# A change to a kernel

A Trainium2 kernel in Tile. Each change is traced through the code before it is run; then its result is given, and at the end why.

## The inputs

From the reference program:

~~~python
D_MODEL = 2048
BATCH = 1
SEQ = 256
DEPTH = 2
CHUNK = 64
Q_BLOCK = 128
HEAD_DIM = 128
N_HEADS = D_MODEL // HEAD_DIM
N_FOX = N_HEADS // 2
N_SB = N_HEADS - N_FOX
N_DSA = N_HEADS
IDX_HEADS = 16
IDX_DIM = 64
TOPK_MAX = 256
D_FF = 4 * D_MODEL
ROPE_THETA = 10000.0
EPS = 1e-6
MIX_WIDTH = N_HEADS * HEAD_DIM
N_EVEN = (DEPTH + 1) // 2
N_ODD = DEPTH // 2
EVEN_SPLITS = [N_FOX * HEAD_DIM, 2 * N_FOX * HEAD_DIM, 3 * N_FOX * HEAD_DIM,
               3 * N_FOX * HEAD_DIM + N_FOX,
               3 * N_FOX * HEAD_DIM + N_FOX + N_SB * HEAD_DIM,
               3 * N_FOX * HEAD_DIM + N_FOX + 2 * N_SB * HEAD_DIM]
EVEN_WIDTH = 3 * N_FOX * HEAD_DIM + N_FOX + 3 * N_SB * HEAD_DIM
ODD_SPLITS = [N_DSA * HEAD_DIM, N_DSA * HEAD_DIM + HEAD_DIM, N_DSA * HEAD_DIM + 2 * HEAD_DIM,
              N_DSA * HEAD_DIM + 2 * HEAD_DIM + IDX_HEADS * IDX_DIM,
              N_DSA * HEAD_DIM + 2 * HEAD_DIM + IDX_HEADS * IDX_DIM + IDX_DIM]
def setup_inputs(seed: int = 0) -> dict:
    key = jax.random.key(seed)
    ks = jax.random.split(key, 16)
    f32 = jnp.float32
    x = jax.random.normal(ks[0], (BATCH, SEQ, D_MODEL), f32)
    c = jax.random.normal(ks[1], (BATCH, D_MODEL), f32)
    offset = jax.random.randint(ks[2], (BATCH, 1), 0, 4096, dtype=jnp.int32)
    positions = (offset + jnp.arange(SEQ, dtype=jnp.int32)[None, :]).astype(jnp.int32)
    ada_w = jax.random.normal(ks[3], (DEPTH, D_MODEL, 6 * D_MODEL), f32) * (0.5 * D_MODEL ** -0.5)
    ada_b = jax.random.normal(ks[4], (DEPTH, 6 * D_MODEL), f32) * 0.02
    norm_g = 1.0 + 0.1 * jax.random.normal(ks[5], (DEPTH, 4, D_MODEL), f32)
    mix_w_out = jax.random.normal(ks[6], (DEPTH, MIX_WIDTH, D_MODEL), f32) * (MIX_WIDTH ** -0.5)
    even_w_in = jax.random.normal(ks[7], (N_EVEN, D_MODEL, EVEN_WIDTH), f32) * (D_MODEL ** -0.5)
    even_b_forget = 3.0 + 0.5 * jax.random.normal(ks[8], (N_EVEN, N_FOX), f32)
    odd_w_in = jax.random.normal(ks[9], (N_ODD, D_MODEL, ODD_WIDTH), f32) * (D_MODEL ** -0.5)
    ff_w1 = jax.random.normal(ks[10], (DEPTH, D_MODEL, D_FF), f32) * (D_MODEL ** -0.5)
    ff_w2 = jax.random.normal(ks[11], (DEPTH, D_FF, D_MODEL), f32) * (D_FF ** -0.5)
    return {"x": x, "c": c, "positions": positions, "ada_w": ada_w, "ada_b": ada_b,
            "norm_g": norm_g, "mix_w_out": mix_w_out, "even_w_in": even_w_in,
            "even_b_forget": even_b_forget, "odd_w_in": odd_w_in,
            "ff_w1": ff_w1, "ff_w2": ff_w2}
def setup_inputs(seed=0):
    import zlib
    import numpy as np
    out = dict(_drawn_inputs(seed))
    spreads = {}
    factors = {}
    for name, (base, spread) in spreads.items():
        noise = np.random.default_rng([zlib.crc32(name.encode()), seed]).standard_normal(out[name].shape)
        drawn = base * np.exp(spread * noise) if base else spread * noise
        out[name] = __import__('jax').numpy.asarray(drawn.astype(out[name].dtype))
    for name, factor in factors.items():
        out[name] = (out[name] * factor).astype(out[name].dtype)
    return out
~~~

## The kernel

This version passes the check below. Parts that the changes do not touch are left out, as marked.

~~~python
from collections import deque
import concourse.bass as bass
import concourse.tile as tile
from concourse import mybir
from concourse.masks import make_identity
F32 = mybir.dt.float32
F32R = mybir.dt.float32r
BF16 = mybir.dt.bfloat16
I32 = mybir.dt.int32
AF = mybir.ActivationFunctionType
ALU = mybir.AluOpType
AX = mybir.AxisListType
PSUM = bass.MemoryType.PSUM
P = 128
D = 2048
KC = D // P
S = 256
NT = S // P
HD = 128
EPS = 1e-6
SCALE = HD ** -0.5
# ... lines 22 to 25 left out
OUT_COLS = ((0, 512), (512, 512), (1024, 512), (1536, 256), (1792, 256))
NACT = 5
# ... lines 28 to 31 left out
AHEAD = 3
class Strip:
    def __init__(self, w, r0, c0, width, mode, src, evac, **kw):
        self.w, self.r0, self.c0, self.width = w, r0, c0, width
        self.mode, self.src, self.evac = mode, src, evac
        self.on_slot = kw.get("on_slot")
        self.after = kw.get("after")
        self.ada = kw.get("ada", 0.0)
        self.adv = kw.get("adv", 0)
        self.kper = 4 if width == 256 else 2
        self.ps = None
        self.need = None
        self.fresh = kw.get("fresh", False)
# ... lines 45 to 50 stand in the diff
    def __init__(self, f, *args):
        self.bank = self.tile = None
        self.started = False
        self.gen = f(self, *args)
def body(tc, x, c, positions, ada_w, ada_b, norm_g, mix_w_out, even_w_in,
         even_b_forget, odd_w_in, ff_w1, ff_w2, inv64, inv32, out):
    nc = tc.nc
    from contextlib import ExitStack
    ctx = ExitStack()
    with ctx:
        cp = ctx.enter_context(tc.tile_pool(name="persist", bufs=1))
        wrp = ctx.enter_context(tc.tile_pool(name="wraw", bufs=3))
        wsp = ctx.enter_context(tc.tile_pool(name="wsplit", bufs=4))
        adp = ctx.enter_context(tc.tile_pool(name="ada", bufs=3))
        acp = ctx.enter_context(tc.tile_pool(name="adacc", bufs=2))
        rp = ctx.enter_context(tc.tile_pool(name="ring", bufs=2))
        sp = ctx.enter_context(tc.tile_pool(name="small", bufs=2))
        pp = ctx.enter_context(tc.tile_pool(name="psum", bufs=1, space=PSUM))
        ctx.enter_context(tc.manual_schedule())
        def ring():
            return rp.tile([P, 512], F32, name="ring", tag="ring")
        free = [pp.tile([P, 512], F32, name=f"bank{i}") for i in range(8)]
        held = [0]
        def aux():
            free.append(free.pop(0))
            return free[-1]
        def take_bank():
            held[0] += 1
            return free.pop(0)
        def give_bank(a):
            held[0] -= 1
            free.append(a)
        def take(me):
            while held[0] >= HELD or len(free) < 2:
# ... lines 85 to 89 left out
        HEADS = cp.tile([P, NACT * 384], F32, name="HEADS")
        heads = [HEADS[:, i * 384:(i + 1) * 384] for i in range(NACT)]
        head_rows = cp.tile([P, NACT, 6], F32, name="head_rows")
        slots = [None] * NACT
# ... lines 94 to 100 stand in the diff
            return QK[:, i * 1024:(i + 1) * 1024].rearrange("p (h s) -> p h s", s=S)
        ident = cp.tile([P, P], F32, name="ident")
        ones = cp.tile([P, P], F32, name="ones")
        SH = cp.tile([P, 1152], F32, name="SH")
        utri, ntri, nones = SH[:, 0:P], SH[:, P:2 * P], SH[:, 2 * P:3 * P]
        KT1, KIT, IDX = SH[:, 0:S], SH[:, 512:768], SH[:, 768:1152]
        V1 = SH[:, 256:512].rearrange("p (t d) -> p t d", d=HD)
        CS = cp.tile([P, KC], F32, name="CS")
        MV = cp.tile([P, 4, 2, KC], F32, name="MV")
        NGT = cp.tile([P, P], F32, name="NGT")
        ST = cp.tile([P, 3, NT, len(OUT_COLS)], F32, name="ST")
        SX = cp.tile([P, NT, 4], F32, name="SX")
        SQ = cp.tile([P, NT], F32, name="SQ")
        RS = cp.tile([P, 2, NT], F32, name="RS")
        DG = cp.tile([P, NT, P], F32, name="DG")
        JUNKA = cp.tile([P, 512], BF16, name="JUNKA")
        JUNKV = cp.tile([P, 512], BF16, name="JUNKV")
        C64 = cp.tile([P, NT, 64], F32, name="C64")
        S64 = cp.tile([P, NT, 64], F32, name="S64")
        C32, S32 = C64[:, :, 0::2], S64[:, :, 0::2]
        BQ = cp.tile([P, 16], F32, name="BQ")
        BF, QM, mhalf = BQ[:, 0:8], BQ[:, 8:12], BQ[:, 12:12 + NT]
        FH = cp.tile([P, NT, 8], F32R, name="FH")
        FN = cp.tile([P, NT, 8], F32, name="FN")
        WI = cp.tile([P, NT, 16], F32, name="WI")
# ... lines 126 to 136 left out
        def ada_load(i):
# ... lines 138 to 141 left out
            c0 = sec * D + hf * 1024
            src = ada_w[l, :, c0:c0 + 1024].rearrange("(j p) n -> p j n", p=P)
            t = adp.tile([P, 1024], F32, name="adat", tag="adat")
            nc.sync.dma_start(t, src[:, j, :])
            ada_tiles[i] = t
        def ada_init(jb):
# ... lines 148 to 150 left out
            c0 = sec * D + hf * 1024
            acc = acp.tile([P, 1024], F32, name="acc", tag="acc")
            nc.gpsimd.memset(acc, 0.0)
            nc.gpsimd.dma_start(acc[0:1, :], ada_b[l:l + 1, c0:c0 + 1024])
            ada_acc[jb] = acc
        def ada_gain(l, sec):
            r = l * 4 + (1 if sec == 2 else 3)
            nc.gpsimd.dma_start(GG, norm_g.rearrange("l i d -> (l i) d")[r:r + 1, :].to_broadcast([P, D]))
        def ada_gate(jb):
            hf, acc = jobs[jb][2], ada_acc[jb]
            for n in range(2):
                ps = aux()
# ... lines 163 to 165 left out
        def attention_gate(l):
            jb = 4 if l == 0 else 16
            while ada_pos[0] < (jb + 2) * KC:
                ada_step()
# ... lines 170 to 178 stand in the diff
                if hf == 0:
                    ada_gain(l, sec)
                ada_gate(jb)
                return
            for n in range(2):
                r = ring()
# ... lines 185 to 187 left out
            def added():
                ps = free.pop(0)
                nc.tensor.matmul(ps[:, 0:32], SEL, SQR, start=True, stop=True)
                unsettled.append(lambda: settle(ps))
            def settle(ps):
                m = SQR.rearrange("p (k c) -> p k c", c=4)
                nc.vector.tensor_tensor(m, ps[:, 0:32].rearrange("p (k c) -> p k c", c=4),
                                        QM.unsqueeze(1).to_broadcast([P, 8, 4]), ALU.mult)
                free.append(ps)
                half = 0 if sec in (0, 1) else 1
                mv = MV[:, l * 2 + half]
                ks = slice(hf * 8, hf * 8 + 8)
                if sec in (1, 4):
                    r = (l * 4 + (0 if sec == 1 else 2)) * KC + hf * 8
                    nc.vector.tensor_reduce(mv[:, 0, ks], m, AX.X, ALU.add)
                    nc.vector.scalar_tensor_tensor(mv[:, 0, ks], mv[:, 0, ks], 1.0, NGT[:, r:r + 8],
# ... lines 204 to 213 left out
        def ada_step():
# ... lines 215 to 227 left out
            if j == 4 and i + KC < ada_limit[0]:
# ... lines 229 to 237 left out
        def ada_ensure(jb):
            while jb not in ada_done:
                ada_step()
            ada_settle(True)
# ... lines 242 to 248 stand in the diff
        SW = ada_w[0, :, 0:2 * D].rearrange("(j p) (s n) -> j p s n", p=P, s=2)
        def part_of(i):
            return next(p for p in range(5) if i < PART_L[p + 1])
        def part_init(p):
            if p > 4:
                return
            acc = acp.tile([P, 1024], F32, name="acc", tag="acc")
# ... lines 256 to 261 left out
            else:
                nc.gpsimd.dma_start(acc[0:1].rearrange("p (s n) -> p s n", s=2),
                                    SB[:, :, PART_K[p][0] * P:PART_K[p][1] * P])
                q_acc[p] = acc
        def part_load(i):
# ... lines 267 to 269 left out
            cs = slice(PART_K[p][0] * P, PART_K[p][1] * P)
# ... lines 271 to 288 left out
        def part_steps(to):
            while q_pos[0] < min(to, PART_L[5]):
                part_step()
# ... lines 292 to 298 left out
        def part_finish(p):
# ... lines 300 to 303 left out
            free.append(ps)
            if p > 0:
                part_init(p + 2)
        def rsqrt_mean(dst, ss):
            n = ss.shape[-1]
            m = sp.tile([P, NT], F32, name="ms", tag="ms")[:, 0:n]
            nc.vector.tensor_scalar(m, ss, 1.0 / D, EPS, ALU.mult, ALU.add)
            nc.gpsimd.tensor_tensor(dst, m, mhalf[:, 0:n], ALU.pow)
        def square_sum(src, dst):
            nc.scalar.activation(JUNKA[:, 0:src.shape[-1]], src, AF.Square, accum_out=dst)
        def transpose(dst, src):
            n = src.shape[0]
            nc.tensor.transpose(dst, src, ident[0:n, 0:n])
        def out_cols(n):
            c0, w = OUT_COLS[n]
            return slice(c0, c0 + w), w
        def out_stats(t, n):
            cs, w = out_cols(n)
            square_sum(Y[:, t, cs], ST[:, 1, t, n:n + 1])
            nc.vector.scalar_tensor_tensor(JUNKV[:, 0:w], X[:, t, cs], 2.0 / D, Y[:, t, cs], ALU.mult, ALU.mult,
                                           accum_out=ST[:, 2, t, n:n + 1])
# ... lines 325 to 339 stand in the diff
                src = ps[i][:, i * S:(i + 1) * S]
                if fast and i == 1:
                    nc.vector.tensor_scalar(tmp[:, i * S:(i + 1) * S], src, gs, sh, ALU.mult, ALU.add)
                else:
                    nc.scalar.activation(tmp[:, i * S:(i + 1) * S], src, AF.Identity, scale=gs, bias=sh)
            ch = slice(2 * k2, 2 * k2 + 2)
# ... lines 346 to 351 stand in the diff
                                           ALU.mult, ALU.add)
        def x_sums(n):
            for t in range(NT):
                square_sum(X[:, t, n * 512:(n + 1) * 512], SX[:, t, n:n + 1])
        def rstd_out(t, n=1):
            red = sp.tile([P, NT], F32, name="red", tag="red", bufs=1)[:, 0:n]
            nc.vector.tensor_reduce(red, ST[:, 0, t:t + n], AX.X, ALU.add)
            rsqrt_mean(RS[:, 0, t:t + n], red)
        def x_square(j):
            if j == 0:
                sx = sp.tile([P, NT], F32, name="sx", tag="sx", bufs=1)
                nc.vector.tensor_reduce(sx, SX, AX.X, ALU.add)
                nc.vector.tensor_scalar(SQ, sx, 1.0 / D, EPS, ALU.mult, ALU.add)
        def rstd_next():
            red = sp.tile([P, 3, NT], F32, name="red3", tag="red3", bufs=1)
            nc.vector.tensor_reduce(red[:, 1:3], ST[:, 1:3], AX.X, ALU.add)
            nc.vector.tensor_scalar_mul(red[:, 1], red[:, 1], 1.0 / D)
            q = sp.tile([P, NT], F32, name="sq", tag="sq", bufs=1)
# ... lines 370 to 379 left out
        def advance():
# ... lines 381 to 388 left out
            for i in range(NACT):
                if slots[i] is not None:
# ... lines 391 to 394 left out
        def busy():
            return bool(pending) or any(g is not None for g in slots)
# ... lines 397 to 399 left out
        posts = deque()
        def post():
            if posts:
                g, after = posts[0]
                try:
                    next(g)
                except StopIteration:
                    posts.popleft()
                    if after:
                        after()
        def drain():
            while busy():
# ... lines 412 to 417 stand in the diff
        def softmax_pv(me, h, v0, v1, e2=0, e5=0):
            L = me.tile
            mx, sm, rc = me.rows[:, 0:2], me.rows[:, 2:4], me.rows[:, 4:6]
# ... lines 421 to 427 left out
            nc.scalar.activation(L[:, 0:128], L[:, 0:128], AF.Copy, scale=rc[:, 0:1])
            nc.scalar.activation(L[:, 128:384], L[:, 128:384], AF.Copy, scale=rc[:, 1:2])
# ... lines 430 to 436 left out
            nc.scalar.activation(L, ps[:, 0:384], AF.Copy)
            for _ in range(e5):
                yield
            nc.tensor.matmul(ps[:, 0:S], v0, L[:, 0:S], start=True, stop=False)
            nc.tensor.matmul(ps[:, P:S], v1, L[:, S:384], start=False, stop=True)
# ... lines 442 to 444 left out
        def qk_natural(A, q, k):
            nc.tensor.matmul(A[:, 0:P], q[:, 0:P], k[:, 0:P], start=True, stop=False, skip_group_check=True)
# ... lines 447 to 460 stand in the diff
            give(me)
            nc.gpsimd.affine_select(diag_blocks(L), diag_blocks(L), [[0, 2], [-1, P]], ALU.is_ge, NEG,
# ... lines 463 to 465 left out
        def sb_head(me, h, q, k):
            yield from take(me)
            A, T = me.bank, me.tile
            nc.tensor.matmul(A[:, 0:S], k[:, 0:P], q, start=True, stop=True)
            nc.tensor.matmul(A[:, S:384], k[:, P:S], q[:, P:S], start=False, stop=True, skip_group_check=True)
            me.started = True
            yield
            nc.scalar.activation(T, A[:, 0:384], AF.Abs)
# ... lines 474 to 477 left out
            nc.vector.scalar_tensor_tensor(T, A[:, 0:384], 0.0, T, ALU.max, ALU.add)
            nc.gpsimd.affine_select(diag_blocks(T), diag_blocks(T), [[0, 2], [1, P]], ALU.is_gt, 0.0,
                                    base=0, channel_multiplier=-1)
            nc.tensor.matmul(A[:, 0:384], ntri, T, start=False, stop=True, skip_group_check=True)
            nc.tensor.matmul(A[:, P:S], nones, T[:, S:384], start=False, stop=True, skip_group_check=True)
            yield
            nc.scalar.activation(T, A[:, 0:384], AF.Exp)
# ... lines 485 to 500 left out
        def rope(dst, src, n, half, cosb, sinb):
# ... lines 502 to 504 left out
            sb = sinb.unsqueeze(1).to_broadcast([P, n, half])
            tmp = ring()[:, 0:n * 2 * half].rearrange("p (h two d) -> p h two d", two=2, d=half)
# ... lines 507 to 533 left out
        def release(st):
            if st.ps:
                free.extend(st.ps)
            st.ps = None
        def mm_slot(st, ks, wh, wl, tiles=range(NT)):
            w = st.width
            if st.ps is None:
                n = 4 if st.mode == "wide" else 2
                while len(free) < n + 1 and posts:
                    post()
                st.ps = [free.pop(0) for _ in range(n)]
# ... lines 545 to 552 stand in the diff
                        o = st.ps[t][:, 0:w]
                        nc.tensor.matmul(o, src[:, k, 0, ts], wh[:, i, 0:w], start=first and i == 0, stop=False)
                        nc.tensor.matmul(o, src[:, k, 0, ts], wl[:, i, 0:w], start=False, stop=False)
                        nc.tensor.matmul(o, src[:, k, 1, ts], wh[:, i, 0:w], start=False,
                                         stop=last and i == len(ks) - 1)
            elif st.mode == "wide":
                for b in range(w // P):
                    o = st.ps[b]
                    bs = slice(b * P, (b + 1) * P)
                    for i, k in enumerate(ks):
                        nc.tensor.matmul(o, wh[:, i, bs], src[:, k].rearrange("p a s -> p (a s)"),
                                         start=first and i == 0, stop=False)
                        nc.tensor.matmul(o[:, S:], wl[:, i, bs], src[:, k, 0, :], start=False,
                                         stop=last and i == len(ks) - 1)
            else:
                for b in range(w // P):
                    o = st.ps[b // 2][:, (b % 2) * S:(b % 2 + 1) * S]
                    bs = slice(b * P, (b + 1) * P)
                    for i, k in enumerate(ks):
                        nc.tensor.matmul(o, wh[:, i, bs], src[:, k, 0, :], start=first and i == 0 and b % 2 == 0,
                                         stop=False, skip_group_check=True)
                        nc.tensor.matmul(o, wh[:, i, bs], src[:, k, 1, :], start=False, stop=False,
                                         skip_group_check=True)
                        nc.tensor.matmul(o, wl[:, i, bs], src[:, k, 0, :], start=False,
                                         stop=last and i == len(ks) - 1, skip_group_check=True)
            if 0 in tiles:
                st.done += len(ks)
        plan = []
        def add(st):
            for q in range(KC // (2 * st.kper)):
                plan.append((st, q))
        def add_dual(a, b):
            plan.extend([(a, 0), (a, 1), (a, 2), (b, 0), (b, 1), (b, 2), (a, 3), (b, 3)])
        def next_ht(phase):
            def f(j):
                if 2 + j < 8:
                    ht_pair(2 + j, phase)
# ... lines 590 to 596 left out
        FU, FS = WI[:, :, 0:8], IDX[:, 0:32].rearrange("p (t h) -> p t h", h=16)
        def sp_v0(off, n, last):
            def f(st):
                for t in range(NT):
# ... lines 601 to 606 stand in the diff
                        nc.vector.tensor_tensor(FU[:, t], st.ps[t][:, n:n + 8], BF, ALU.add)
            return f
        def ev_v0(off, n, last):
            def f(st):
                for t in range(NT):
                    y = Y[:, t, off:off + n]
                    nc.vector.tensor_tensor(y, st.ps[t][:, 0:n], y, ALU.add)
                yield
                if last:
                    u = sp.tile([P, NT, 8], F32, name="u", bufs=1)
                    a = sp.tile([P, NT, 8], F32, name="a", bufs=1)
                    for t in range(NT):
                        nc.vector.tensor_tensor(u[:, t], st.ps[t][:, n:n + 8], FU[:, t], ALU.add)
                    st.release()
                    yield
                    nc.scalar.activation(a, u, AF.Abs)
                    nc.scalar.activation(a, a, AF.Exp, scale=-1.0)
                    yield
# ... lines 625 to 632 stand in the diff
                    nc.tensor.matmul(ps[:, 0:8], utri, LOGF[:, 0], start=True, stop=True)
                    nc.tensor.matmul(ps[:, 8:16], ones, LOGF[:, 0], start=True, stop=False)
                    nc.tensor.matmul(ps[:, 8:16], utri, LOGF[:, 1], start=False, stop=True)
                    nc.vector.tensor_copy(FN.rearrange("p t h -> p (t h)"), ps[:, 0:16])
# ... lines 637 to 651 stand in the diff
            def f(st):
                t = qk_tile(i)
                for c in range(2):
                    nc.scalar.activation(t[:, 2 * c:2 * c + 2, :].rearrange("p a b -> p (a b)"), st.ps[c],
                                         AF.Copy, scale=scale)
            return f
        def sp_q(i, scale):
            def f(st):
                (ev_q if st.done == st.spill_at[0] else ev_q_more)(i, scale)(st)
            return f
        def ev_q_more(i, scale):
            def f(st):
                t = qk_tile(i)
                for c in range(2):
                    tc = t[:, 2 * c:2 * c + 2, :].rearrange("p a b -> p (a b)")
                    nc.vector.scalar_tensor_tensor(tc, st.ps[c], scale, tc, ALU.mult, ALU.add)
            return f
        readers = []
        def all_started(tasks):
            while not all(g.started for g in tasks):
                advance()
        def after_k(head, hs, i):
            def f():
# ... lines 675 to 703 stand in the diff
        def ev_out(n):
            cs, w = out_cols(n)
            def late():
                for t in range(NT):
                    y = Y[:, t, cs]
                    nc.vector.tensor_tensor(y, y, GG[:, cs], ALU.mult)
                    out_stats(t, n)
                    yield
            def f(st):
                for t in range(NT):
                    y, ps = Y[:, t, cs], st.ps[t][:, 0:w]
                    square_sum(ps, ST[:, 0, t, n:n + 1])
                    if not gate_on[0]:
                        nc.scalar.activation(y, ps, AF.Copy)
                    else:
                        nc.vector.tensor_tensor(y, ps, GG[:, cs], ALU.mult)
                        if st.flush and t == 1:
                            rstd_out(0, NT)
                        out_stats(t, n)
                if not gate_on[0]:
                    gated.append(late())
                yield
            return f
        def junction(phase, need, limit):
            def f():
# ... lines 729 to 732 left out
                ada_ahead(limit * KC)
                rstd_next()
                diag_rstd()
                ht_pair(0, phase, True)
                ht_pair(1, phase)
                for t in range(NT):
# ... lines 739 to 745 stand in the diff
                ada_gain(l, 2)
            def gate():
                attention_gate(l)
                gate_on[0] = True
                posts.extend((g, None) for g in gated)
# ... lines 751 to 759 left out
            sts[1].on_slot = settle
            if l == 0:
                sts[2].on_slot = lambda j: gain() if j == GJ - 2 else gate() if j == GJ else None
            add_dual(sts[0], sts[1])
            for st in sts[2:]:
                add(st)
            sts[-1].flush = True
            sts[-1].on_slot = x_square
            sts[-1].after = junction(phase, *((5, 18) if l == 0 else (17, 20)))
        out_proj(0, 1, RA0, 1)
        def ev_w1(g):
            def f(st):
                both = []
                for i in range(2):
                    a = ring().rearrange("p (b s) -> p b s", s=S)
                    for b in range(2):
                        ps = st.ps[2 * i + b]
                        nc.scalar.activation(a[:, b], ps[:, S:], AF.Copy)
# ... lines 778 to 785 stand in the diff
                    nc.scalar.activation(OT[:, ch, 0, :], a, AF.Copy)
                    nc.vector.tensor_sub(OT[:, ch, 1, :], a, OT[:, ch, 0, :])
            return f
        def ev_w2(l, q, n):
            def f(st):
                cs, w = out_cols(n) if q == 3 else (slice(n * 512, (n + 1) * 512), 512)
                for t in range(NT):
                    y, ps = Y[:, t, cs], st.ps[t][:, 0:w]
                    if q == 0:
                        nc.scalar.activation(y, ps, AF.Copy)
                    elif q < 3:
                        nc.vector.tensor_tensor(y, ps, y, ALU.add)
                    else:
                        whole = ring()[:, 0:w]
                        nc.vector.tensor_tensor(whole, ps, y, ALU.add)
                        square_sum(whole, ST[:, 0, t, n:n + 1])
                        nc.vector.tensor_tensor(y, whole, GG[:, cs], ALU.mult)
                        if st.flush and l == 0 and t == 1:
                            rstd_out(0, NT)
                        if st.flush and l == 1:
                            rstd_out(t)
                            for c0 in range(0, D, 512):
                                x_update(t, c0, 512)
                                nc.sync.dma_start(out[0, t * P:(t + 1) * P, c0:c0 + 512], X[:, t, c0:c0 + 512])
                        if l == 0:
                            out_stats(t, n)
                    yield
            return f
        def mlp(l, phase, ada, after):
            for q in range(4):
                for g in range(4):
                    add(Strip(ff_w1[l], 0, q * 2048 + g * 512, 512, "wide", HT, ev_w1(g), ada=ada,
# ... lines 818 to 824 stand in the diff
                    if l == 0 and q == 3 and n == len(cols) - 1:
                        st.on_slot = x_square
                    if q == 3:
# ... lines 828 to 833 left out
        def qit(pr):
            return QIT[:, pr // 4, (pr % 4) * S:(pr % 4 + 1) * S]
        def tr_pair(dst, a, b, scale=1.0):
            ps = aux()
            transpose(ps[:, 0:P], a)
            transpose(ps[:, P:S], b)
            nc.scalar.activation(dst, ps[:, 0:S], AF.Copy, scale=scale)
# ... lines 841 to 959 left out
        ps = aux()
        transpose(ps[:, 0:KC], cj)
        nc.scalar.activation(CS, ps[:, 0:KC], AF.Silu)
        ps = aux()
        transpose(ps[:, 0:P], ng)
        nc.vector.tensor_copy(NGT, ps[:, 0:P])
        nc.gpsimd.dma_start(BF, even_b_forget[0:1, :].to_broadcast([P, 8]))
        raws = {}
        def load_raw(i):
            if i >= len(plan) or i in raws:
                return
            st, q = plan[i]
            nk = 2 * st.kper
            r = wrp.tile([P, 2048], F32, name="wraw", tag="wraw").rearrange("p (k n) -> p k n", k=nk)
            raws[i] = r
            if i >= 3:
                load_rows(i, 0, nk)
        def load_rows(i, k0, k1):
            st, q = plan[i]
            r0 = st.r0 + (q * 2 * st.kper + k0) * P
            nc.sync.dma_start(raws[i][:, k0:k1, 0:st.width],
                              st.w[r0:r0 + (k1 - k0) * P, st.c0:st.c0 + st.width].rearrange("(k p) n -> p k n", p=P))
        convs = {}
        order = [(i, h) for h in range(2) for i in range(3)]
        order += [(i, h) for i in range(3, len(plan)) for h in range(2)]
        def convert(s, part):
            if s >= len(order):
# ... lines 987 to 996 stand in the diff
                convs[s] = (wh, wl)
                return
            wh, wl = convs[s]
            nc.vector.tensor_sub(wl[:, :, 0:w], r, wh[:, :, 0:w])
            if h:
                load_raw(i + 3)
        for i in range(3):
            load_raw(i)
# ... lines 1005 to 1008 left out
        part_steps(3)
        sx = sp.tile([P, NT], F32, name="sx", tag="sx", bufs=1)
# ... lines 1011 to 1041 stand in the diff
                    advance()
            ks = range(j * st.kper, (j + 1) * st.kper)
            if s < nslots - 4:
                mm_slot(st, ks, wh, wl)
# ... lines 1046 to 1051 stand in the diff
                r, n = s - begin, phase_ends[p] - begin
                l0, l1 = PART_L[p + 1], PART_L[p + 2]
                if r < n - 2:
# ... lines 1055 to 1060 stand in the diff
                else:
                    part_steps(l1 + 2)
                    if p == 3:
                        for _ in range(NX):
                            ada_step()
            else:
                owed += st.ada * st.width * st.kper / 1024
            if st.on_slot and st.fresh and j < 6:
                owed, kept = 0.0, kept + owed
            elif kept:
                owed += min(kept, KR)
                kept -= min(kept, KR)
            while owed >= 1.0:
                owed -= 1.0
                ada_step()
            if st.adv:
                advance()
            if st.on_slot:
                st.on_slot(j)
            post()
            if st.done in st.spill_at:
                st.spill(st)
                st.release()
            if st.done == KC:
                if st.need is not None:
                    ada_ensure(st.need)
                g = st.evac(st)
                if g is None:
# ... lines 1089 to 1091 left out
                else:
                    posts.append((then(g, st.release), st.after))
                    if st.flush:
                        assert not gated
                        if rest:
                            while len(posts) > 1:
                                post()
                            post()
                            for ks, wh, wl in rest:
                                mm_slot(st, ks, wh, wl, [1])
                        while posts:
# ... lines 1103 to 1108 stand in the diff
_OUTS = [((1, 256, 2048), 'float32')]
def kernel(**inputs):
    import numpy as _np
# ... lines 1112 to 1117 left out
    for half in (64, 32):
        given[f"inv{half}"] = (10000.0 ** (-_np.arange(half, dtype=_np.float64) / half)).astype(_np.float32)[None]
    arrays, args = {}, []
    for name, a in given.items():
        arrays[f"in_{name}_dram"] = a
        args.append(nc.dram_tensor(f"in_{name}_dram", a.shape, _mybir.dt.from_np(a.dtype), kind="ExternalInput").ap())
    for i, (shape, dtype) in enumerate(_OUTS):
        dt = _mybir.dt.from_np(_np.dtype(dtype))
        args.append(nc.dram_tensor(f"out_{i}_dram", shape, dt, kind="ExternalOutput").ap())
# ... lines 1127 to 1131 left out
~~~

## The check

Each version is built for the chip and then run in the instruction-level simulator with its race detector on. The run must end, and the outputs must be finite and agree with the reference within bounds. A version can fail by a data race, a semaphore race, a deadlock, NaN or inf, wrong values, a read of memory that it has not written, or a refusal by the build. The simulator fills memory that was never written with NaN and refuses most reads of bytes that still belong to an earlier tile. Tile gives a tile its slot at its first write; tiles of one tag take their slots in the order in which the code first writes them, while other ready work may be reordered; a deadlock over slots is found when the kernel is built.

## Change 1, to the kernel above

~~~diff
--- before.py
+++ after.py
@@ -45,6 +45,7 @@
         self.mixer = kw.get("mixer", False)
         self.flush = kw.get("after") is not None
         self.done = 0
+        self.plain = kw.get("plain", False)
         self.spill_at = kw.get("spill_at", ())
         self.spill = kw.get("spill")
 class Task:
@@ -94,7 +95,19 @@
         X = cp.tile([P, NT, D], F32, name="X")
         Y = cp.tile([P, NT, D], F32, name="Y")
         HT = cp.tile([P, KC, 2, S], F32R, name="HT")
-        OT = cp.tile([P, KC, 2, S], F32R, name="OT")
+        opened = []
+        late = {}
+        def open_early():
+            early = tc.tile_pool(name="early", bufs=1)
+            ep = early.__enter__()
+            opened.append(early)
+            return (ep.tile([P, KC, S], F32, name="HF"),
+                    [ep.tile([P, 1024], F32, name=f"eb{i}") for i in range(4)])
+        def open_late():
+            opened.pop().__exit__(None, None, None)
+            op = ctx.enter_context(tc.tile_pool(name="late", bufs=1))
+            late["OT"] = op.tile([P, KC, 2, S], F32R, name="OT")
+        HF, eb = open_early()
         QK = cp.tile([P, 3072], F32, name="QK")
         GG = QK[:, 0:D]
         def qk_tile(i):
@@ -170,9 +183,12 @@
             ada_gate(jb)
             ada_gate(jb + 1)
             ada_done.update((jb, jb + 1))
+        kept_rings = [0]
         def ada_finish(jb):
             l, sec, hf = jobs[jb]
             acc = ada_acc[jb]
+            while kept_rings[0]:
+                post()
             if sec == 2:
                 return
             if sec == 5:
@@ -242,7 +258,7 @@
         ada_limit = [6 * KC]
         PART_K = ((0, 2), (2, 4), (4, 8), (8, 12), (12, 16))
         PART_L = (0, 8, 16, 32, 48, 64)
-        q_bufs = [QK[:, 1024:2048], QK[:, 2048:3072], HEADS[:, 0:1024]]
+        q_bufs = eb + [HEADS[:, 0:1024]]
         q_bufs += [adp.tile([P, 1024], F32, name="adat", tag="adat") for _ in range(3)]
         q_acc, q_tiles, q_pos, q_sums = {}, {}, [0], {}
         SB = ada_b[0:1, 0:2 * D].rearrange("o (s n) -> o s n", s=2)
@@ -325,15 +341,13 @@
         def diag_rstd():
             for t in range(NT):
                 nc.scalar.activation(DG[:, t], ident, AF.Copy, scale=RS[:, 1, t:t + 1])
-        def ht_pair(k2, phase, fast=False):
-            ps = aux()
-            ps = [ps, aux()] if fast else [ps, ps]
+        def ht_mm(k2, ps):
             for i in range(2):
                 for t in range(NT):
                     k = 2 * k2 + i
                     nc.tensor.matmul(ps[i][:, i * S + t * P:i * S + (t + 1) * P], X[:, t, k * P:(k + 1) * P],
                                      DG[:, t], start=True, stop=True)
-            tmp = ring()
+        def ht_split(k2, phase, ps, tmp, fast=False):
             for i in range(2):
                 k = 2 * k2 + i
                 gs, sh = MV[:, phase, 0, k:k + 1], MV[:, phase, 1, k:k + 1]
@@ -346,6 +360,21 @@
             t3 = tmp.rearrange("p (b s) -> p b s", s=S)
             nc.vector.tensor_copy(HT[:, ch, 0, :], t3)
             nc.vector.tensor_sub(HT[:, ch, 1, :], t3, HT[:, ch, 0, :])
+        def ht_pair(k2, phase, fast=False):
+            ps = aux()
+            ps = [ps, aux()] if fast else [ps, ps]
+            ht_mm(k2, ps)
+            ht_split(k2, phase, ps, ring(), fast)
+        turned = {}
+        def ht_turn(k2):
+            turned[k2] = free.pop(0)
+            ht_mm(k2, [turned[k2]] * 2)
+        def ht_first(k2):
+            if k2 not in turned:
+                ht_turn(k2)
+            ps = turned.pop(k2)
+            ht_split(k2, 0, [ps, ps], HF[:, 2 * k2:2 * k2 + 2].rearrange("p b s -> p (b s)"))
+            free.append(ps)
         def x_update(t, c0, w):
             cs = slice(c0, c0 + w)
             nc.vector.scalar_tensor_tensor(X[:, t, cs], Y[:, t, cs], RS[:, 0, t:t + 1], X[:, t, cs],
@@ -412,6 +441,7 @@
                 advance()
         mixed = set()
         def put_ot(h, po):
+            OT = late["OT"]
             nc.scalar.activation(OT[:, h, 0, :], po[:, 0:S], AF.Copy)
             nc.vector.tensor_sub(OT[:, h, 1, :], po[:, 0:S], OT[:, h, 0, :])
             mixed.add(h)
@@ -447,14 +477,16 @@
             nc.tensor.matmul(A[:, P:384], q[:, P:S], k, start=False, stop=False, skip_group_check=True)
         def diag_blocks(T):
             return T.rearrange("p (b j) -> p b j", j=P)[:, 0::2, :]
-        FROW = OT[0:16, 14].rearrange("p a s -> p (a s)")[:, 0:384]
-        PICK = OT[0:16, 12:14].rearrange("p c a s -> p (c a s)").rearrange("p (h m) -> p h m", h=8)
+        def frow():
+            return late["OT"][0:16, 14].rearrange("p a s -> p (a s)")[:, 0:384]
+        def pick():
+            return late["OT"][0:16, 12:14].rearrange("p c a s -> p (c a s)").rearrange("p (h m) -> p h m", h=8)
         def fox_head(me, h, q, k):
             yield from take(me)
             A, L = me.bank, me.tile
             qk_natural(A, q, k)
             me.started = True
-            nc.tensor.matmul(A[:, 0:384], PICK[:, h], FROW, start=False, stop=True, skip_group_check=True)
+            nc.tensor.matmul(A[:, 0:384], pick()[:, h], frow(), start=False, stop=True, skip_group_check=True)
             yield
             nc.scalar.activation(L[:, 0:P], A[:, 0:P], AF.Identity, bias=FN[:, 0, h:h + 1])
             nc.scalar.activation(L[:, P:384], A[:, P:384], AF.Identity, bias=FN[:, 1, h:h + 1])
@@ -545,8 +577,19 @@
                 st.release = lambda st=st: release(st)
             first = ks[0] in (0, *st.spill_at)
             last = ks[-1] + 1 in (KC, *st.spill_at)
-            src = st.src
-            if st.mode == "wmov":
+            src = late["OT"] if st.src is None else st.src
+            if st.plain:
+                for t in tiles if st.mode == "wmov" else range(w // P):
+                    for i, k in enumerate(ks):
+                        if st.mode == "wmov":
+                            nc.tensor.matmul(st.ps[t][:, 0:w], HF[:, k, t * P:(t + 1) * P], wh[:, i, 0:w],
+                                             start=first and i == 0, stop=last and i == len(ks) - 1)
+                        else:
+                            nc.tensor.matmul(st.ps[t // 2][:, (t % 2) * S:(t % 2 + 1) * S],
+                                             wh[:, i, t * P:(t + 1) * P], HF[:, k],
+                                             start=first and i == 0 and t % 2 == 0,
+                                             stop=last and i == len(ks) - 1, skip_group_check=True)
+            elif st.mode == "wmov":
                 for t in tiles:
                     ts = slice(t * P, (t + 1) * P)
                     for i, k in enumerate(ks):
@@ -601,6 +644,8 @@
                     if st.done != st.spill_at[0]:
                         y = Y[:, t, off:off + n]
                         nc.vector.tensor_tensor(y, st.ps[t][:, 0:n], y, ALU.add)
+                        if last:
+                            nc.vector.tensor_tensor(FU[:, t], st.ps[t][:, n:n + 8], FU[:, t], ALU.add)
                         continue
                     nc.scalar.activation(Y[:, t, off:off + n], st.ps[t][:, 0:n], AF.Copy)
                     if last:
@@ -625,8 +670,6 @@
                     nc.scalar.activation(a, a, AF.Ln, bias=1.0)
                     yield
                     nc.vector.scalar_tensor_tensor(LOGF, u, 0.0, a, ALU.min, ALU.subtract)
-                    nc.vector.tensor_tensor(a[0:16, 0], ident[0:16, 0:8], ident[0:16, 8:16], ALU.add)
-                    nc.vector.tensor_copy(PICK, a[0:16, 0].unsqueeze(2).to_broadcast([16, 8, P]))
                     yield
                     yield
                     ps = aux()
@@ -637,15 +680,18 @@
                     nc.scalar.activation(FH, FN, AF.Copy, scale=-1.0)
                     nc.vector.tensor_copy(FS[:, :, 0:8], FH)
                     nc.vector.scalar_tensor_tensor(FS[:, :, 8:16], FN, -1.0, FH, ALU.mult, ALU.subtract)
-                    yield
-                    yield
-                    ps = aux()
-                    for t in range(NT):
-                        transpose(ps[0:16, t * P:(t + 1) * P], FS[:, t])
-                    nc.scalar.activation(FROW[:, 0:P], ps[0:16, 0:P], AF.Copy)
-                    nc.scalar.activation(FROW[:, P:384], ps[0:16, 0:S], AF.Copy)
                 yield
             return f
+        def pick_rows():
+            a = sp.tile([16, 8], F32, name="pk", tag="pk", bufs=1)
+            nc.vector.tensor_tensor(a, ident[0:16, 0:8], ident[0:16, 8:16], ALU.add)
+            nc.vector.tensor_copy(pick(), a.unsqueeze(2).to_broadcast([16, 8, P]))
+        def sum_rows():
+            ps = aux()
+            for t in range(NT):
+                transpose(ps[0:16, t * P:(t + 1) * P], FS[:, t])
+            nc.scalar.activation(frow()[:, 0:P], ps[0:16, 0:P], AF.Copy)
+            nc.scalar.activation(frow()[:, P:384], ps[0:16, 0:S], AF.Copy)
         W0 = even_w_in[0]
         RA0 = 1.05
         def ev_q(i, scale):
@@ -675,29 +721,45 @@
                 readers[:] = [Task(head, h, qk_tile(i)[:, j], qk_tile(2)[:, j]) for j, h in enumerate(hs)]
                 pending.extend(readers)
             return f
-        first = [Strip(W0, 0, 0, 512, "wstat", HT, ev_q_more(0, SCALE), spill_at=(4, 12), spill=sp_q(0, SCALE))]
+        sa = dict(spill_at=(4, 8, 12), plain=True)
+        first = [Strip(W0, 0, 0, 512, "wstat", HT, ev_q_more(0, SCALE), spill=sp_q(0, SCALE), **sa)]
         for i in range(2):
             a = (1024 + i * 512, 512, False)
-            first.append(Strip(W0, 0, 5128 + i * 512, 512, "wmov", HT, ev_v0(*a),
-                               spill_at=(4, 12), spill=sp_v0(*a)))
+            first.append(Strip(W0, 0, 5128 + i * 512, 512, "wmov", HT, ev_v0(*a), spill=sp_v0(*a), **sa))
         second = []
         for c0, n, lastv in ((2048, 344, False), (2392, 344, False), (2736, 336, True)):
             a = (c0 - 2048, n, lastv)
-            second.append(Strip(W0, 0, c0, 344, "wmov", HT, ev_v0(*a), spill_at=(8,), spill=sp_v0(*a)))
-        for us, q in ((first, 0), (second, 0), (second, 1), (first, 1), (first, 2), (second, 2), (second, 3), (first, 3)):
+            second.append(Strip(W0, 0, c0, 344, "wmov", HT, ev_v0(*a), spill_at=(4, 12), spill=sp_v0(*a)))
+        third = [Strip(W0, 0, c0, 512, "wstat", HT, ev_q_more(i, sc), spill_at=(8,), spill=sp_q(i, sc))
+                 for c0, i, sc in ((1024, 2, 1.0), (512, 1, SCALE))]
+        (fa, fb, fc), (sa, sb, sc), (ga, gb) = first, second, third
+        for q, us in ((0, (fa, fb, fc, sa, ga, sb, gb, sc)), (1, (ga, fa, gb, fb, fc, sa, sb, sc)),
+                      (2, (sa, sb, sc, fa, ga, fb, gb, fc)), (3, (sa, sb, sc, ga, gb, fa, fb, fc))):
             plan.extend((u, q) for u in us)
-        phase_ends = (3, 12, 24, 36)
-        for u in first + second:
+        phase_ends = (3, 16, 32, 48)
+        EARLY = 64
+        for u in first + second + third:
             u.ada = RA0
+        def first_heads(j):
+            if j == 0:
+                pick_rows()
+            if j == 1:
+                while posts:
+                    post()
+                sum_rows()
+                after_k(fox_head, range(4), 0)()
         for head, qb, kb in ((fox_head, 0, 1024), (sb_head, 3080, 4104)):
             for g in range(2):
-                if (head, g) != (fox_head, 0):
+                if (head, g) == (fox_head, 0):
+                    continue
+                if head is not fox_head:
                     add(Strip(W0, 0, qb + g * 512, 512, "wstat", HT, ev_q(g, SCALE), ada=RA0, adv=1))
                 k_evac = ev_q(2, 1.0)
                 def kev(st, k_evac=k_evac):
                     all_started(readers)
                     k_evac(st)
                 add(Strip(W0, 0, kb + g * 512, 512, "wstat", HT, kev, ada=RA0, adv=1,
+                          on_slot=first_heads if head is fox_head else None,
                           after=after_k(head, range(g * 4, g * 4 + 4), g)))
         gate_on = [False]
         gated = []
@@ -739,7 +801,7 @@
                     x_update(t, 512, 512)
             return f
         def out_proj(l, phase, ada, adv):
-            sts = [Strip(mix_w_out[l], 0, c0, w, "wmov", OT, ev_out(n), mixer=True, ada=ada, adv=adv)
+            sts = [Strip(mix_w_out[l], 0, c0, w, "wmov", None, ev_out(n), mixer=True, ada=ada, adv=adv)
                    for n, (c0, w) in enumerate(OUT_COLS)]
             def gain():
                 all_started(readers)
@@ -778,8 +840,11 @@
                         nc.vector.tensor_tensor(a[:, b], ps[:, 0:S], a[:, b], ALU.add)
                     both.append(a)
                 st.release()
+                OT = late["OT"]
+                kept_rings[0] = 2
                 for i, a in enumerate(both):
                     yield
+                    kept_rings[0] -= 1
                     nc.scalar.activation(a, a, AF.Relu)
                     nc.scalar.activation(a, a, AF.Square)
                     ch = slice(4 * g + 2 * i, 4 * g + 2 * i + 2)
@@ -818,7 +883,7 @@
                               on_slot=next_ht(phase) if q == 0 and g == 0 else None, fresh=q == 0 and g == 0))
                 cols = OUT_COLS if q == 3 else [(n * 512, 512) for n in range(4)]
                 for n, (c0, w) in enumerate(cols):
-                    st = Strip(ff_w2[l], q * 2048, c0, w, "wmov", OT, ev_w2(l, q, n), ada=ada,
+                    st = Strip(ff_w2[l], q * 2048, c0, w, "wmov", None, ev_w2(l, q, n), ada=ada,
                                after=after if q == 3 and n == len(cols) - 1 else None)
                     if l == 0 and q == 0 and n == 0:
                         st.on_slot = lambda j: rope_loads() if j == 0 else rope_tables() if j == 6 else None
@@ -987,10 +1052,16 @@
                 return
             i, h = order[s]
             st, q = plan[i]
+            if st.plain and part:
+                return
             w = st.width
             n = st.kper
             r = raws[i][:, n * h:n * h + n, 0:w]
+            if st.plain:
+                convs[s] = (r, None)
+                return
             if part == 0:
+                assert s not in convs
                 wh = wsp.tile([P, 1024], F32R, name="wh", tag="wh").rearrange("p (k n) -> p k n", k=n)
                 wl = wsp.tile([P, 1024], F32R, name="wl", tag="wl").rearrange("p (k n) -> p k n", k=n)
                 nc.scalar.activation(wh[:, :, 0:w], r, AF.Copy)
@@ -1011,31 +1082,29 @@
         nc.vector.tensor_reduce(sx, SX, AX.X, ALU.add)
         rsqrt_mean(RS[:, 1], sx)
         diag_rstd()
-        part_steps(6)
-        convert(0, 0)
-        convert(0, 1)
+        ht_turn(0)
         part_steps(8)
         part_sum(0)
         part_finish(0)
-        ht_pair(0, 0)
-        for s in range(1, AHEAD):
-            convert(s, 0)
-            convert(s, 1)
+        ht_first(0)
         for i in range(3):
             load_rows(i, 2, 4)
+        for s in range(AHEAD):
+            convert(s, 0)
         owed = kept = 0.0
         nslots = len(order)
         rest = []
         for s in range(nslots):
             i, half = order[s]
             st, q = plan[i]
-            convert(s + AHEAD, 0)
+            if s + AHEAD < nslots and order[s + AHEAD][0] in raws:
+                convert(s + AHEAD, 0)
             j = 2 * q + half
             if s + 1 in phase_ends:
                 p = phase_ends.index(s + 1) + 1
                 part_finish(p)
                 for k2 in range(PART_K[p][0] // 2, PART_K[p][1] // 2):
-                    ht_pair(k2, 0)
+                    ht_first(k2)
             wh, wl = convs.pop(s)
             if st.mixer:
                 while not mixed.issuperset(range(j * st.kper, (j + 1) * st.kper)):
@@ -1046,6 +1115,10 @@
             else:
                 mm_slot(st, ks, wh, wl, [0])
                 rest.append((ks, wh, wl))
+            if st.plain and half:
+                load_raw(i + 3)
+            if s + 1 == EARLY:
+                open_late()
             if s < phase_ends[-1]:
                 p = sum(s >= e for e in phase_ends)
                 begin = phase_ends[p - 1] if p else 0
@@ -1055,6 +1128,7 @@
                     part_steps(l0 + round((l1 - l0) * (r + 1.5) / (n - 1)))
                 elif r == n - 2:
                     part_steps(l1)
+                    ht_turn(PART_K[p + 1][0] // 2)
                     part_sum(p + 1)
                     if p == 3:
                         ada_ahead(6 * KC)
@@ -1103,6 +1177,8 @@
                             post()
                     elif len(posts) == 1:
                         post()
+            if s + AHEAD not in convs:
+                convert(s + AHEAD, 0)
             convert(s + AHEAD, 1)
 _INS = ['x', 'c', 'positions', 'ada_w', 'ada_b', 'norm_g', 'mix_w_out', 'even_w_in',
         'even_b_forget', 'odd_w_in', 'ff_w1', 'ff_w2']
~~~

### Trace

**Step 1. Inventory, in diff order.**
- Strip: new flag `plain`.
- `OT` leaves the persistent pool. Pool "early" holds `HF` [P,16,256] F32 and four `eb` [P,1024]. `open_late` closes it and opens pool "late" with `OT`.
- `kept_rings` makes `ada_finish` post first.
- `q_bufs`: 3 views + 3 adat tiles become 5 + 3, and QK drops out.
- `ht_pair` splits into `ht_mm` and `ht_split`. `ht_turn` and `ht_first` own a bank through `turned` and fill `HF` and `HT`.
- `put_ot`, `frow()` and `pick()` look up `late["OT"]`.
- `mm_slot`: `src` None means OT; a plain branch uses fp32 `HF` with raw weights.
- `sp_v0` also adds to FU. `pick_rows` and `sum_rows` leave `ev_v0` (new tag "pk").
- The plan has 32 entries over `first`, `second`, `third`; `phase_ends` is (3,16,32,48), `EARLY` 64, and `first_heads` starts heads 0-3.
- `out_proj` and `ff_w2` pass None. `ev_w1` sets `kept_rings`.
- `convert`: plain path and assert. Main loop: late `convert`, `load_raw` for plain, `open_late`, `ht_turn`.

**Step 2. Is HT still filled for the non-plain strips?** `second` and `third` read `HT`. `ht_split` ends with `tensor_copy(HT[:, ch, 0, :], t3)` and the subtraction, with tmp = `HF[:, 2*k2:2*k2+2]`, 512 columns. Both copies exist for each pair. Pairs: 0 before the loop, 1 at s=2, 2-3 at s=15, 4-5 at s=31, 6-7 at s=47. Slots 3-5 use k 2,3 (pair 1). Slots 16-31 use k 4..7 (pairs 2,3), so every chunk precedes its reader.

**Step 3. Plain matmuls.** In "wmov", stationary `HF[:, k, 128 columns]` and moving `wh[:, i, 0:512]` are both F32, with 512 outputs in one bank. In "wstat", t=0 starts bank 0 at i=0. t=1 has start False over cleared bits and so overwrites its half. t=2 starts `ps[1]`. No second start lands in a bank while it accumulates. With spills at 4, 8, 12, `first` is true at k=0,4,8,12 and `last` at the slots ending 4, 8, 12, 16. This is sound under the Trainium skill's PSUM rule that a first matmul clears the whole bank's bits on the quadrants it writes, here all of them.

**Step 4. Spill arithmetic.** For `sc`: at done 4, FU = ps + BF. At done 12 Y is added to, and FU is added to by the new line. At 16, u = ps + FU. The k ranges 0-3, 4-11, 12-15 are each counted once. `ga`: at done 8 `ev_q(2, 1.0)`, at 16 `ev_q_more`. `fa`: copy at 4, adds at 8, 12, 16, each scaled. Q group 1 goes to tile 1 and K group 0 to tile 2, as `after_k(..., range(4), 0)` and the g=1 call expect.

**Step 5. Do the banks suffice?** q0 slots: fa,fb,fc 0-5, sa 6-7, ga 8-9, sb 10-11, gb 12-13, sc 14-15. At s=14 ga, gb and sc hold 6, leaving 2. `ht_turn(2)` takes one. `part_sum(2)` takes presumably one, since `part_finish` appends one; its body is left out. Free may be 0. Before the next pop: `post()` with empty `posts`, then at s=15 `part_finish(2)` appends one and `ht_first(2)` another. `ht_first(3)` pops and returns. `mm_slot` at s=15 keeps its banks. s=30 holds sa,sb,sc and s=46 holds ga,gb,fc: the same count. At s=1 fa and fb hold 4, leaving 2 after both takes; s=2 returns them before fc pops. In q3, ga and gb hold 4 and sa takes 2; sb's `while len(free) < n + 1 and posts` drains sa. The counts close, narrowly.

**Step 6. Raw weight slots, three buffers.** Plain strips load i+3 after their half-1 matmul, the others on `convert` of h=1. s=3: `load_raw(3)`; 6 was not in raws at the top, so the bottom `convert(6, 0)` catches it. s=4: `load_raw(4)`, then `convert(7, 1)` calls `load_raw(6)`. s=5: `load_raw(5)`. First writes therefore run 3,4,6,5. Could 6 wait for itself? Live are 2,3,4. Tile 3's last reader is the subtraction just issued. If slot 2 were given instead, it is freed by the matmul of s=5, which needs HF pair 1 and rows already loaded, nothing behind DMA 6. Neither assignment forms a cycle. The inversion recurs at each plain-to-split change with the same shape. `convert(8, 0)` at s=5 finds raws[4]; mid plan, s=2i+1 needs raws[i+2], loaded by s=2i-1.

**Step 7. Converted slots.** Could a slot be converted twice? The top call stores `convs[s]`, the bottom tests `not in convs`, and pop removes only s. For plain, part 1 returns. wh still lives across four slots with four buffers.

**Step 8. Lifetime of early against late.** The plan is 32 entries, 64 slots; fc's half 1 is s=63. `open_late` follows its `mm_slot`, the last HF reader. The part loads end at 64 steps by s=47, so eb is finished. fc's evac after it reads PSUM and Y only. The first OT write is `pick_rows` at slot 64. The early pool is the last opened, so it closes in stack order, and its tiles' readers are tracked for the new owner's writes. The `late` generator inside `ev_out` shadows the dict only locally.

**Step 9. Space.** Early is 16384 + 4·4096 = 32768 bytes; OT is 16·2·256·4 = 32768. Printed persistent tiles, OT included, come to about 129704; the ring, weight and ada pools 81920; sum 211624 against about 212800. Small tiles and the left-out ones follow, so the full total cannot be formed. The growth is one [16,8] tile, 32 bytes. A refusal is possible only if the passing build stood within that.

**Step 10. Fox rows.** `first_heads(0)` writes pick from ident. At j=1 posts drain, so FS and FN are complete, then `sum_rows` transposes FS and fills both parts of frow. Only then are tasks queued. `kev` runs `all_started(readers)` before overwriting K tile 2. pick and frow sit in OT heads 12-14; heads 0-3 write OT 0-3. Both matmul operands remain F32R views with 16 partitions.

**Step 11. QK early writes.** ga's spill writes tile 2 at s=17 while part loads continue. The old buffers in QK would collide, but `q_bufs = eb + [HEADS...]` moves them away. HEADS is first used by heads after s=65. How `part_load` indexes eight buffers is left out.

**Step 12. kept_rings.** `ev_w1` sets 2 on its first post and decrements after each yield; it stays at the head of `posts` until finished. `ada_finish`'s loop advances exactly that generator. Nothing in its body calls `ada_step`, so there is no re-entry. Both rings are consumed before `ring()` is asked again.

**Step 13. Other OT users.** Printed readers are `put_ot`, `mm_slot`, `ev_w1`, frow and pick, all through `late`. A left-out use cannot be judged.

**Step 14. Weighing.** No printed line yields a fault. The riskiest new access is OT on HF's bytes, closed by `if s + 1 == EARLY: open_late()` after slot 63's `mm_slot`. Bank exhaustion at s=14, 30, 46 comes next and is closed by `part_finish` and `ht_first` returning banks before any pop. The forecast is a pass, with residual risk in space and unseen lines.

Verdict before the run: it passes the check (chance of passing: 79 in 100).

### Result

The version passed the check. It also gave the right result on a Trainium2 chip.

## Why change 1 passed

A near version deadlocked:

~~~text
DeadlockException: Deadlock detected!
Tile acc_9209 (needed by I-9210, InstMemset from kernel.py::166) is waiting for a slot of tag 'acc' (without tag= or offset=, a tile's tag is its name) of pool 'adacc' (bufs=2); all of that tag's slots are held by acc_8261, acc_8693.
Tile ring_9073 (needed by I-9074, InstStreamTranspose from kernel.py::198) is waiting for a slot of tag 'ring' (without tag= or offset=, a tile's tag is its name) of pool 'ring' (bufs=2); all of that tag's slots are held by ring_9043, ring_9048.
[cut]
~~~

From that version to this one:

~~~diff
--- before.py
+++ after.py
@@ -184,7 +184,10 @@
             ada_gate(jb + 1)
             ada_done.update((jb, jb + 1))
+        kept_rings = [0]
         def ada_finish(jb):
             l, sec, hf = jobs[jb]
             acc = ada_acc[jb]
+            while kept_rings[0]:
+                post()
             if sec == 2:
                 return
@@ -642,4 +645,6 @@
                         y = Y[:, t, off:off + n]
                         nc.vector.tensor_tensor(y, st.ps[t][:, 0:n], y, ALU.add)
+                        if last:
+                            nc.vector.tensor_tensor(FU[:, t], st.ps[t][:, n:n + 8], FU[:, t], ALU.add)
                         continue
                     nc.scalar.activation(Y[:, t, off:off + n], st.ps[t][:, 0:n], AF.Copy)
@@ -837,6 +842,8 @@
                 st.release()
                 OT = late["OT"]
+                kept_rings[0] = 2
                 for i, a in enumerate(both):
                     yield
+                    kept_rings[0] -= 1
                     nc.scalar.activation(a, a, AF.Relu)
                     nc.scalar.activation(a, a, AF.Square)
~~~

The easiest place to break was the two-buffer `ring` tag during `ev_w1`. Each of its two tiles `a` is written before the first `yield`. The Relu, Square and splits of the first tile come only after that `yield`, and those of the second only after the next. Meanwhile the main loop may run `ada_step`, and `ada_finish` calls `r = ring()`.

In the near version nothing kept that call out of the window. Its message shows ring_9073, needed by an InstStreamTranspose, waiting while ring_9043 and ring_9048 hold both slots. These are likely the two `a` tiles, whose last readers were not yet issued. The acc_9209 memset waiting behind acc_8261 and acc_8693 is likely the knock-on: an accumulator whose finish cannot complete.

Here `kept_rings[0] = 2` marks the window, and `while kept_rings[0]: post()` runs the held generator until both tiles' readers are issued before a new ring is asked for. The rule comes from the message: a tag's slot is not given again while its holders still have unissued readers. The kernel before the change had the same yields and no such guard. Its ada steps likely did not finish a job inside the window (not run separately).

The FU addition repairs values, not slots. Without it the forget sums for k 4 to 11 would be lost (not run).

The trace in hindsight. The forecast was right. Step 12 decided it: it finds the generator at the head of `posts`, no re-entry, and both rings consumed before `ring()` is asked again. Step 4 closes the FU sum. The printed space terms recount to 129704 + 81920 = 211624, and the held banks to 6 at s=14, 30 and 46. Step 14 ranks OT on HF's bytes and bank exhaustion as the riskiest and does not name the ring window, where the near version failed. Steps 5, 9, 11 and 13 rested partly on left-out lines (`part_sum`, the small tiles, `part_load`, other OT users). The pass settles those doubts for the build and the simulator.

To carry over. When a change shifts when background work runs, check every generator that keeps tiles of a small tag across a yield against each caller that takes the same tag in between.
